# A change to a kernel

A Trainium2 kernel in raw Bass. Each change is traced through the code before it is run; then its result is given, and at the end why.

## The inputs

From the reference program:

~~~python
D_MODEL = 1024
BATCH = 1
SEQ = 512
DEPTH = 2
N_MIXERS = 2
HEAD_DIM = 128
N_MAIN_HEADS = 12
N_MEM_HEADS = 4
N_MEM = 256
INNER = (N_MAIN_HEADS + N_MEM_HEADS) * HEAD_DIM
MAIN_W = N_MAIN_HEADS * HEAD_DIM
MEM_W = N_MEM_HEADS * HEAD_DIM
RET_KEY_DIM = HEAD_DIM // 2
BLOCK_Q = 128
RET_CHUNK = 128
ROPE_BASE = 10000.0
EPS = 1e-6
NEG = -1e30
FOX_IN = 3 * MAIN_W + N_MAIN_HEADS + MEM_W + INNER
RET_IN = 2 * N_MAIN_HEADS * RET_KEY_DIM + MAIN_W + MEM_W + INNER
N_FOX = len(range(0, DEPTH, N_MIXERS))
N_RET = len(range(1, DEPTH, N_MIXERS))
DEPTH_2 = 1
DILATED_PATTERNS = ((128, 1), (512, 4), (2048, 16))
N_GROUPS = len(DILATED_PATTERNS)
HEADS_PER_GROUP = 4
N_HEADS_A = N_GROUPS * HEADS_PER_GROUP
QKV_WIDTH = N_HEADS_A * HEAD_DIM
ATTN_OUT = HEADS_PER_GROUP * HEAD_DIM
CONV_DIM = D_MODEL
CONV_WIDTH = 31
D_FF = 2816
FFN_CONV_WIDTH = 3
N_BUCKETS = 32
MAX_DISTANCE = 2048
IN_WIDTH = 3 * QKV_WIDTH + 2 * CONV_DIM + 2 * D_MODEL
RMS_EPS = 1e-6
LN_EPS = 1e-5
def setup_inputs(seed=0):
    out = dict(first_inputs(seed))
    for name, value in second_inputs(seed + 1).items():
        if name != "x":
            out[name + "_2"] = value
    return out
def setup_inputs(seed=0):
    import zlib
    import numpy as np
    out = dict(_drawn_inputs(seed))
    spreads = {}
    factors = {'mem_norm_g': 8.0, 'b_gate_2': 8.0, 'conv_ln_b_2': 3.381, 'ffn_conv_b_2': 3.38}
    for name, (base, spread) in spreads.items():
        noise = np.random.default_rng([zlib.crc32(name.encode()), seed]).standard_normal(out[name].shape)
        drawn = base * np.exp(spread * noise) if base else spread * noise
        out[name] = __import__('jax').numpy.asarray(drawn.astype(out[name].dtype))
    for name, factor in factors.items():
        out[name] = (out[name] * factor).astype(out[name].dtype)
    return out
~~~

## The kernel

This version passes the check below. Parts that the changes do not touch are left out, as marked.

~~~python
from contextlib import ExitStack
from typing import NamedTuple
import concourse.bass as bass
import numpy as np
from concourse import mybir
F32 = mybir.dt.float32
F32R = mybir.dt.float32r
BF16 = mybir.dt.bfloat16
ALU = mybir.AluOpType
ACT = mybir.ActivationFunctionType
AX = mybir.AxisListType.X
P = 128
S = 512
D = 1024
KC = D // P
NT = S // P
NMEM = 256
MT = NMEM // P
HEADS = 12
# ... lines 20 to 31 left out
JOINED = 4
CONV = 31
FFC = 3
D_FF = 2816
FC = D_FF // P
REACH = 640
BUCKETS = 32
TAPS_GLU, TAPS_DIL = 12, 6
# ... lines 40 to 45 stand in the diff
    nb: int
# ... lines 47 to 54 stand in the diff
        return (self.G + k) % 2
def phases():
    out, B, G = {}, 0, 0
    for name, turns, nb, ng in (
        ("forget", 1, 1, 1), ("fox", HEADS, 4, 4), ("mem0", MEM_HEADS, 4, 4), ("wo0", KC // 2, 4, 2),
        ("ret", HEADS // 2, 6, 6), ("mem1", MEM_HEADS, 4, 4), ("wo1", KC // 2, 4, 2),
        ("glu", KC, 2, 2), ("dil", 1, 9 * JOINED, 9 * JOINED), ("mix", KC, 4, 4),
        ("out", KC // 2, 2, 2), ("up", FC, 2, 2), ("down", KC // 2, 6, 2)):
# ... lines 63 to 69 left out
def build(nc, t, out):
    PH, TOTAL = phases()
    order = list(PH)
    ctx = ExitStack()
    with ctx:
        def sb(name, shape, dt=F32, scope=ctx):
            return scope.enter_context(nc.sbuf_tensor(name, shape, dt))
        def pb(name):
            return ctx.enter_context(nc.psum_tensor(name, [P, 512], F32))
        def sem(name):
            return ctx.enter_context(nc.semaphore(name))
# ... lines 81 to 94 stand in the diff
        sq = sb("sq", [P, S])
# ... lines 96 to 101 left out
        with ExitStack() as begin:
            xin = sb("xin", [P, NT, D], F32, begin)
            memin = sb("memin", [P, MT, D], F32, begin)
            vrows = sb("vrows", [V_ROWS, P], F32, begin)
            dwrows = sb("dwrows", [CONV, D], F32, begin)
# ... lines 107 to 113 stand in the diff
            Oh = sb("Oh", [P, INNER // P, S], F32R, one)
# ... lines 115 to 136 left out
        with ExitStack() as two:
# ... lines 138 to 160 left out
            with ExitStack() as mix:
                Gh = sb("Gh", [P, KC, S], F32R, mix)
                Gl = sb("Gl", [P, KC, S], F32R, mix)
                ya = sb("ya", [P, S], F32, mix)
                mixed = sb("mixed", [P, S], F32, mix)
        with ExitStack() as three:
            Y = sb("Y", [P, KC, S], F32, three)
            with ExitStack() as ending:
# ... lines 169 to 176 stand in the diff
            gw = sb("gw", [P, S], F32, three)
            ff = sb("ff", [P, S], F32, three)
        proj = [pb(f"proj{i}") for i in range(2)]
        A = [pb(f"A{i}") for i in range(4)]
        PV = pb("PV")
# ... lines 182 to 184 left out
        b_dram = nc.dram_tensor("bias_scratch", (HEADS, GROUPS * REACH), F32, kind="Internal").ap()
# ... lines 186 to 192 stand in the diff
        evac = sem("evac")
        in_x, in_mem, in_vec, in_const = sem("in_x"), sem("in_mem"), sem("in_vec"), sem("in_const")
        in_rope, in_bucket, in_c, in_btab = sem("in_rope"), sem("in_bucket"), sem("in_c"), sem("in_btab")
        in_decay = [sem(f"in_decay{e}") for e in range(2)]
        act_turn, sp_turn = sem("act_turn"), sem("sp_turn")
        c_stored, b_stored = sem("c_stored"), sem("b_stored")
        dve_own, act_own = sem("dve_own"), sem("act_own")
        consts, rb_set = sem("consts"), sem("rb_set")
        turned0 = sem("turned0")
        taken0 = sem("taken0")
        mem_sq, mem_rms, mem_scaled, mem_turned, mem_hi, mem_lo = (sem(x) for x in ("mem_sq", "mem_rms", "mem_scaled", "mem_turned", "mem_hi", "mem_lo"))
        b_made, b_out, o_last = sem("b_made"), sem("b_out"), sem("o_last")
        h_hi, h_ready = sem("h_hi"), sem("h_ready")
        sq_ready, sq2_ready, acc_done = sem("sq_ready"), sem("sq2_ready"), sem("acc_done")
        stats, rms_ready, sq2_scaled = sem("stats"), sem("rms_ready"), sem("sq2_scaled")
        f_step, f_act, c_ready = sem("f_step"), sem("f_act"), sem("c_ready")
        scores, maxed, exped, normed = sem("scores"), sem("maxed"), sem("exped"), sem("normed")
        turned, probs_out, pv_done, o_done = sem("turned"), sem("probs_out"), sem("pv_done"), sem("o_done")
        v_turned, v_out, z_tanh, gated = sem("v_turned"), sem("v_out"), sem("z_tanh"), sem("gated")
        r_scores, r_decayed, r_pv, r_ob, r_ms, r_rms, r_out = (sem(x) for x in ("r_scores", "r_decayed", "r_pv", "r_ob", "r_ms", "r_rms", "r_out"))
# ... lines 213 to 216 left out
        d_scores, d_maxed, d_exped, d_normed, d_turned, d_out, d_pv = (sem(x) for x in ("d_scores", "d_maxed", "d_exped", "d_normed", "d_turned", "d_out", "d_pv"))
# ... lines 218 to 224 left out
        def since(eng, s, value):
            if not isinstance(value, int) or value > 0:
                eng.wait_ge(s, value)
        def apart(eng, counter):
            eng.sem_inc(counter, 1)
        class Own:
# ... lines 231 to 237 left out
            def turns(self, first, last, per, i):
                self.start = self.base + self.k
                self.base, self.k, self.per = self.start + (i - first) * per, 0, per
                self.end = self.start + (last - first) * per
# ... lines 242 to 254 left out
        def source(name, i, b):
            if name == "forget":
                return w_fox, 3 * MAIN_W, 0, 8
            if name == "fox":
                return w_fox, i * P + [0, MAIN_W, 2 * MAIN_W, Z_FOX][b], 0, 8
            if name in ("mem0", "mem1"):
                L = int(name[-1])
                main, qm, zz = ((w_fox, QM_FOX, Z_FOX), (w_ret, QM_RET, Z_RET))[L]
                return ((main, i * P + qm, 0, 8), (w_kv[L], i * P, 0, 8), (w_kv[L], i * P + MEM_W, 0, 8),
                        (main, i * P + (zz + MAIN_W), 0, 8))[b]
            if name in ("wo0", "wo1"):
                return w_o[int(name[-1])], i * (2 * P) + (b % 2) * P, 8 * (b // 2), 8
            if name == "ret":
                col = i * (2 * P) + [Z_RET, Z_RET + P, V_RET, V_RET + P][b] if b < 4 else i * P + (b - 4) * HEADS * DK
                return w_ret, col, 0, 8
            if name == "glu":
                return w_win, i * P + (GLU0 + b * D), 0, 8
            if name == "dil":
                j, (g, c) = b // 9, divmod(b % 9, 3)
                return w_win, c * QKV + (g * JOINED + j) * P, 0, 8
            if name == "mix":
                return ((w_win, i * P + GATES0, 0, 8), (w_win, i * P + (GATES0 + D), 0, 8), (w_pw, i * P, 0, 8),
                        (w_ao, i * P, 0, 4))[b]
            if name == "out":
                return w_o2, i * (2 * P) + b * P, 0, 8
            if name == "up":
                return w_up, i * P + b * D_FF, 0, 8
            if name == "down":
                return w_dn, i * (2 * P) + (b // 3) * P, 8 * (b % 3), (8, 8, 6)[b % 3]
# ... lines 284 to 297 stand in the diff
            for i in range(NT):
                sp.dma_start(xin[:, i, :], t["x"][0, i * P:(i + 1) * P, :]).then_inc(in_x, 16)
            load("forget", 0, 0)
            for name in order[1:]:
                if TURNS[name] == 1:
# ... lines 303 to 315 stand in the diff
                    sp.wait_ge(o_dve, x - 3)
                else:
                    sp.wait_ge(o_act, x + 1 if x < 4 else x - 1)
                sp.dma_start(out[0, i * P:(i + 1) * P, h * S:(h + 1) * S],
                             otile[:, i, h * S:(h + 1) * S]).then_inc(stored, 16)
# ... lines 321 to 332 stand in the diff
            pool.dma_start(dwrows[:], t["conv_dw_w_2"][0]).then_inc(in_bucket, 16)
            for c in range(FFC):
                pool.dma_start(ffrows[:, c, :], t["ffn_conv_w_2"][0, c].rearrange("(a p) -> a p", p=P)).then_inc(in_bucket, 16)
            pool.dma_start(ffrows[:, 3, :], t["ffn_conv_b_2"][0].rearrange("(a p) -> a p", p=P)).then_inc(in_bucket, 16)
            pool.memset(rb[:], 1.0).then_inc(rb_set, 1)
# ... lines 338 to 346 stand in the diff
            pool.dma_start(rcos[:], t["c_cos"]).then_inc(in_rope, 16)
            pool.dma_start(rsin[:], t["c_sin"]).then_inc(in_rope, 16)
            def fox_turn(i):
# ... lines 350 to 357 left out
                else:
                    pool.wait_ge(scores, 4 * i)
                    row = c_dram[:, bass.ds(i, 1), :].rearrange("a b n -> a (b n)")
# ... lines 361 to 375 stand in the diff
                for g in range(GROUPS):
                    w = 256 if g == 0 else S
# ... lines 378 to 432 stand in the diff
                own.settle()
                f(dst[:], src[:], ACT.Exp, scale=-0.5).then_inc(rms_ready, 1)
            for x, row, rows in (("norm_g", V_NORM, 16), ("final_norm_g", V_FINAL, 8), ("mem_norm_g", V_MEM, 8),
# ... lines 436 to 440 left out
                v = v.rearrange("a n -> (a n)") if len(v.shape) == 2 else v
# ... lines 442 to 450 stand in the diff
# ... lines 451 to 519 left out
            def ret_square(r):
# ... lines 521 to 523 left out
                f(osq, PV[:], ACT.Square).then_inc(r_ob, 1)
# ... lines 525 to 530 left out
            def ret_swap(i, b):
                ph = PH["ret"]
                act.wait_ge(w_used, ph.n(i, b) + 1)
                src = proj[ph.bank(b)]
                for a in range(4):
                    ins = f(swapped[32 * a:32 * a + 32, :], src[32 * (a ^ 1):32 * (a ^ 1) + 32, :], ACT.Copy)
                ins.then_inc(r_swap, 1)
# ... lines 538 to 562 stand in the diff
                    since(act, r_table, i * 2 + e)
                    f(ztanh[:], z[e][:], ACT.Tanh, scale=0.5).then_inc(r_tanh, 1)
            def wo_step(name, i, kk):
# ... lines 566 to 575 left out
                act.wait_ge(evac, ph.g(i, kk) + 1)
# ... lines 577 to 602 left out
# ... lines 603 to 613 stand in the diff
            with act.Fori(1, MEM_HEADS) as i:
                softmax_turn("mem1", i, i + u, "mem")
# ... lines 616 to 620 left out
# ... lines 621 to 633 stand in the diff
# ... lines 634 to 642 left out
            def d_result(h):
                act.wait_ge(d_pv, NT * (h + 1))
                f(Ah[:, h, :], PV[:], ACT.Copy).then_inc(d_hi, 1)
            def d_vtok(h, g):
                act.wait_ge(d_vturned, GROUPS * h + g + 1)
                f(dv[h % 2][g][:].rearrange("p a b -> p (a b)"), VT[:], ACT.Copy).then_inc(d_v, 1)
# ... lines 649 to 697 left out
            last = JOINED - 1
# ... lines 699 to 718 left out
            def post_square(name, c, k, gi):
                act.wait_ge(evac, gi + 1)
                act.wait_ge(acc_done, k)
# ... lines 722 to 731 stand in the diff
                f(Hh[:, c, :], X[:, c, :], ACT.Identity, scale=vec[:, V_FPRE + c:V_FPRE + c + 1]).then_inc(h_hi, 1)
                since(act, x_sq_used, c - 1)
# ... lines 734 to 738 left out
            def up_last(i):
# ... lines 740 to 742 left out
# ... lines 743 to 752 stand in the diff
                    apart(act, act_turn)
# ... lines 754 to 772 stand in the diff
                act.wait_ge(o_turned, x + 1)
                f(otile[:, i, h * S:(h + 1) * S], piece[x][:], ACT.Copy).then_inc(o_act, 1)
        @block.vector
        def _(dve):
            own = Own(dve, dve_own)
            tt, ts, stt = dve.tensor_tensor, dve.tensor_scalar, dve.scalar_tensor_tensor
            def ch(x, c):
# ... lines 780 to 785 stand in the diff
# ... lines 786 to 790 left out
            ts(vec[:, V_HALFGATE:V_HALFGATE + 16], vec[:, V_BGATE:V_BGATE + 16], 0.5, None, ALU.mult).then_inc(taken0, 1)
            for step in range(KC + 1):
# ... lines 793 to 796 left out
                if step:
                    c = step - 1
                    dve.wait_ge(h_hi, c + 1)
                    stt(Hl[:, c, :], X[:, c, :], vec[:, V_NORM + c:V_NORM + c + 1], Hh[:, c, :].bitcast(F32),
                        ALU.mult, ALU.subtract).then_inc(h_ready, 1)
            dve.wait_ge(rms_ready, 1)
# ... lines 803 to 825 left out
            tt(f_a, f_x, f_a, ALU.subtract).then_inc(f_step, 1)
# ... lines 827 to 829 left out
# ... lines 830 to 836 stand in the diff
# ... lines 837 to 840 left out
                ts(negmax, tops, -1.0, None, ALU.mult).then_inc(maxed, 1)
# ... lines 842 to 923 left out
            def ret_turn(i, before):
                ph = PH["ret"]
                for b in range(2):
                    arrived("ret", i, b)
                    since(dve, r_table, i * 2 + (b - 1))
                    tt(z[b][:], proj[ph.bank(b)][:], rms[:], ALU.mult).then_inc(evac, 1)
                    if b == 0 and before:
                        ret_decay(i * 2 - 2, 0, i - 1)
                arrived("ret", i, 2)
                tt(vT[:], proj[ph.bank(2)][:], rms[:], ALU.mult).then_inc(evac, 1)
                if before:
                    ret_decay(i * 2 - 1, 1, i - 1)
                if before:
                    ret_out(i * 2 - 2, 0)
                arrived("ret", i, 3)
                dve.wait_ge(r_vturned, i * 2 + 1)
                tt(vT[:], proj[ph.bank(3)][:], rms[:], ALU.mult).then_inc(evac, 1)
                if before:
                    ret_out(i * 2 - 1, 1)
                rope(i, 4, q)
                rope(i, 5, k)
                for e in range(2):
                    dve.wait_ge(r_tanh, i * 2 + (e + 1))
                    stt(gate[e][:], ztanh[:], 1.0, z[e][:], ALU.add, ALU.mult).then_inc(r_table, 1)
# ... lines 948 to 995 left out
            dve.wait_ge(rms_ready, 2)
# ... lines 997 to 999 left out
# ... lines 1000 to 1008 stand in the diff
            with dve.Fori(1, MEM_HEADS) as i:
                own.turns(1, MEM_HEADS, 4, i)
# ... lines 1011 to 1017 left out
            dve.wait_ge(rms_ready, 3)
# ... lines 1019 to 1021 left out
            dve.wait_ge(rms_ready, 4)
# ... lines 1023 to 1041 left out
            conv = convolution()
# ... lines 1043 to 1056 stand in the diff
                own.settle()
                stt(cin[:, c, CONV - 1:], ctanh, 1.0, cval, ALU.add, ALU.mult).then_inc(g_in, 1)
                dve.wait_ge(g_in, c + 1)
            def d_soft(h, i):
# ... lines 1061 to 1072 left out
                ts(negmax[:, 0:1], rinv[:, 1:2], -1.0, None, ALU.mult).then_inc(d_maxed, 1)
# ... lines 1074 to 1082 left out
            def layer_norm(b):
# ... lines 1084 to 1095 left out
                if 6 <= b:
                    for c in (2 * b - 12, 2 * b - 11):
                        dve.wait_ge(l_hi, c + 1)
                        stt(Cl[:, c, :], C[:, c, :], 0.5, Ch[:, c, :].bitcast(F32), ALU.mult, ALU.subtract).then_inc(l_lo, 1)
            ph = PH["dil"]
            for h in range(JOINED):
                for b in range(9):
                    g, c = divmod(b, 3)
                    nb = 9 * h + b
                    arrived("dil", 0, nb)
                    src = proj[ph.bank(nb)][:]
                    if c == 0:
                        stt(dq[h % 2][g][:], src, SCALE, rms[:], ALU.mult, ALU.mult).then_inc(evac, 1)
                    elif c == 1:
                        tt(dk[h % 2][g][:, ::-1], src, rms[:], ALU.mult).then_inc(evac, 1)
# ... lines 1111 to 1116 stand in the diff
                    if h < JOINED - 1:
# ... lines 1118 to 1128 left out
            def mix_gate(i, b):
                arrived("mix", i, b)
                tt(mg[:], proj[PH["mix"].bank(b)][:], rms[:], ALU.mult).then_inc(evac, 1)
# ... lines 1132 to 1146 left out
            last = JOINED - 1
# ... lines 1148 to 1204 left out
            dve.wait_ge(rms_ready, 6)
# ... lines 1206 to 1208 left out
            def up_last(i, part):
# ... lines 1210 to 1217 left out
                    stt(ff[:], cg[:], 0.5, cv[:], ALU.mult, ALU.mult).then_inc(u_f, 1)
# ... lines 1219 to 1230 stand in the diff
                    dve.wait_ge(u_conv0, i * 2 + (b + 1))
                    own.mark(stt(dst[:], src[:, 1:1 + S], taps_of(i, 1, b), dst[:], ALU.mult, ALU.add))
                    own.settle()
                    ins = stt(dst[:], src[:, 0:S], taps_of(i, 0, b), dst[:], ALU.mult, ALU.add)
                    if b == 0:
# ... lines 1236 to 1245 stand in the diff
            dve.wait_ge(stats, 4)
            own.mark(dve.memset(acc[:], 0.0))
            own.settle()
            def down_turn(i):
                for b in range(6):
                    if b % 3 == 2:
                        kk = b // 3
# ... lines 1253 to 1261 stand in the diff
                    c = step
# ... lines 1263 to 1269 left out
                dve.tensor_copy(otile[:, i, S:2 * S], piece[NT + i][:]).then_inc(o_dve, 1)
# ... lines 1271 to 1279 stand in the diff
                dst = proj[ph.bank(kk)][:, 0:n]
                ah, al, base = acts
                for c in range(chunks):
                    if each:
                        each(c)
                    xh, xl = ah[:, base + c, 0:n], al[:, base + c, 0:n]
                    mm(dst, whi[s][:, c, :], xh, start=(first and c == 0), stop=False)
                    mm(dst, whi[s][:, c, :], xl, start=False, stop=False)
                    ins = mm(dst, wlo[s][:, c, :], xh, start=False, stop=(last and c == chunks - 1))
                ins.then_inc(w_used, 1)
            H = (Hh, Hl, 0)
# ... lines 1291 to 1293 left out
            pe.transpose(PV[:, 0:V_ROWS], vrows[:], ident[0:V_ROWS, 0:V_ROWS]).then_inc(turned0, 1)
# ... lines 1295 to 1414 left out
            def ret_values(r, e):
                pe.wait_ge(r_decayed, r + 1)
# ... lines 1417 to 1426 left out
            def ret_turn_values(i, e):
                pe.wait_ge(evac, PH["ret"].g(i, 2 + e) + 1)
                since(pe, r_v, i * 2 + e)
# ... lines 1430 to 1460 stand in the diff
                    if u and b == 0:
# ... lines 1462 to 1469 left out
            def statistics(k, bank=VT, source=acc):
                pe.wait_ge(acc_done, k)
                mm(bank[:], mean_d[:], source[:], start=True, stop=True).then_inc(stats, 1)
# ... lines 1473 to 1481 left out
            with pe.Fori(1, KC // 2) as i:
                wo_turn("wo0", i, 0)
# ... lines 1484 to 1493 stand in the diff
            with pe.Fori(1, MEM_HEADS) as i:
                softmax_turn("mem1", i, i + u, "mem")
# ... lines 1496 to 1501 left out
            products("glu", 0, 0, 0, H, each=lambda c: pe.wait_ge(h_ready, 2 * KC + c + 1))
            statistics(2 * KC)
# ... lines 1504 to 1512 stand in the diff
                since(pe, d_out, NT * h + i)
# ... lines 1514 to 1582 left out
            pe.wait_ge(d_lo, JOINED)
            products("mix", 0, 3, 3, (Ah, Al, 0), chunks=JOINED)
            with pe.Fori(1, KC) as i:
                products("mix", i, 0, 0, H)
                products("mix", i, 1, 1, H)
                products("mix", i, 2, 2, (Ch, Cl, 0))
# ... lines 1589 to 1597 stand in the diff
                    pe.wait_ge(rms_ready, 5)
# ... lines 1599 to 1601 left out
# ... lines 1602 to 1619 stand in the diff
# ... lines 1620 to 1653 left out
# ... lines 1654 to 1660 stand in the diff
# ... lines 1661 to 1665 left out
~~~

## The check

Each version is built for the chip and then run in the instruction-level simulator with its race detector on. The run must end, and the outputs must be finite and agree with the reference within bounds. A version can fail by a data race, a semaphore race, a deadlock, NaN or inf, wrong values, a read of memory that it has not written, or a refusal by the build. The simulator fills memory that was never written with NaN and refuses most reads of bytes that still belong to an earlier tile.

## Change 1, to the kernel above

~~~diff
--- before.py
+++ after.py
@@ -40,6 +40,8 @@
 TRI = [0, 512, 896, 1152]
 GELU_C = 0.7978845608028654
 GELU_A = 0.044715
+RING = 4
+HI_AHEAD, LO_AHEAD = 3, 2
 class Phase(NamedTuple):
     B: int
     G: int
@@ -47,8 +49,10 @@
     ng: int
     def n(self, i, b):
         return i * self.nb + (self.B + b)
-    def slot(self, b):
-        return (self.B + b) % 2
+    def place(self, par, b):
+        return par * self.nb + self.B + b
+    def slot(self, par, b):
+        return self.place(par, b) % RING
     def g(self, i, k):
         return i * self.ng + (self.G + k)
     def bank(self, k):
@@ -81,14 +85,15 @@
         X = sb("X", [P, KC, S])
         Hh = sb("Hh", [P, KC, S], F32R)
         Hl = sb("Hl", [P, KC, S], F32R)
-        wraw = [sb(f"wraw{s}", [P, KC, P]) for s in range(2)]
-        whi = [sb(f"whi{s}", [P, KC, P], F32R) for s in range(2)]
-        wlo = [sb(f"wlo{s}", [P, KC, P], F32R) for s in range(2)]
+        whi = [sb(f"whi{s}", [P, KC, P], F32R) for s in range(RING)]
+        with ExitStack() as landing:
+            wraw = [sb(f"wraw{s}", [P, KC, P], F32, landing) for s in range(RING)]
+        wlo = [sb(f"wlo{s}", [P, KC, P], F32R) for s in range(RING)]
         ident = sb("ident", [P, P])
         identb = sb("identb", [P, P], BF16)
         mean_d = sb("mean_d", [P, P])
         vec = sb("vec", [P, V_COLS])
-        dwT = sb("dwT", [P, KC * CONV])
+        dwT = sb("dwT", [P, KC * CONV + 8])
         ffT = sb("ffT", [P, 4 * 2 * FC])
         rms = sb("rms", [P, S])
         acc = sb("acc", [P, S])
@@ -107,7 +112,7 @@
             ffrows = sb("ffrows", [2 * FC, 4, P], F32, begin)
             memsq = sb("memsq", [P, D], F32, begin)
             squared = sb("squared", [P, S], F32, begin)
-            rb = sb("rb", [BUCKETS + 1, HEADS], F32, begin)
+            rb = sb("rb", [BUCKETS + 1, HEADS + 4], F32, begin)[:, 0:HEADS]
             hot = sb("hot", [BUCKETS + 1, GROUPS * REACH], F32, begin)
             bias_rows = sb("bias_rows", [HEADS, GROUPS * REACH], F32, begin)
         with ExitStack() as one:
@@ -169,8 +174,8 @@
                 otile = sb("otile", [P, NT, D], F32, ending)
             Fh = sb("Fh", [P, FC, S], F32R, three)
             Fl = sb("Fl", [P, FC, S], F32R, three)
-            ug = sb("ug", [P, S + FFC - 1], F32, three)
-            uv = sb("uv", [P, S + FFC - 1], F32, three)
+            ug = sb("ug", [P, S + 16], F32, three)
+            uv = sb("uv", [P, S + 16], F32, three)
             cg = sb("cg", [P, S], F32, three)
             cv = sb("cv", [P, S], F32, three)
             gs = sb("gs", [P, S], F32, three)
@@ -186,7 +191,7 @@
         def bias_ap(g, j):
             return bass.AP(b_dram.tensor, (g * JOINED + j) * GROUPS * REACH + g * REACH,
                            [[1, P], [1, 256 if g == 0 else S]])
-        w_landed = [sem(f"w_landed{s}") for s in range(2)]
+        w_landed = [sem(f"w_landed{s}") for s in range(RING)]
         w_hi = sem("w_hi")
         w_lo = sem("w_lo")
         w_used = sem("w_used")
@@ -284,14 +289,16 @@
         TURNS = {"forget": 1, "fox": HEADS, "mem0": MEM_HEADS, "wo0": KC // 2, "ret": HEADS // 2,
                  "mem1": MEM_HEADS, "wo1": KC // 2, "glu": KC, "dil": 1, "mix": KC, "out": KC // 2,
                  "up": FC, "down": KC // 2}
+        def pairs(name):
+            return 1 if PH[name].nb % RING == 0 else 2
         block = ctx.enter_context(nc.Block())
         @block.sync
         def _(sp):
-            def load(name, i, b):
+            def load(name, i, b, par=0):
                 ph = PH[name]
-                n, s = ph.n(i, b), ph.slot(b)
+                n, s = ph.n(i, b), ph.slot(par, b)
                 w, col, row, rows = source(name, i, b)
-                since(sp, w_lo, n - 1)
+                since(sp, w_used, n - (RING - 1))
                 apart(sp, sp_turn)
                 sp.dma_start(wraw[s][:, 0:rows, :], w[:, row:row + rows, bass.ds(col, P)]).then_inc(w_landed[s], 16)
             sp.dma_start(ident[:], t["c_ident"]).then_inc(in_const, 16)
@@ -303,13 +310,18 @@
                     for b in range(PH[name].nb):
                         load(name, 0, b)
                     continue
-                first = 1 if name == "fox" else 0
-                if first:
+                if name == "fox":
                     for b in range(4):
                         load(name, 0, b)
-                with sp.Fori(first, TURNS[name]) as i:
-                    for b in range(PH[name].nb):
-                        load(name, i, b)
+                    with sp.Fori(1, TURNS[name]) as i:
+                        for b in range(4):
+                            load(name, i, b)
+                    continue
+                pars = pairs(name)
+                with sp.Fori(0, TURNS[name] // pars) as h:
+                    for par in range(pars):
+                        for b in range(PH[name].nb):
+                            load(name, h * pars + par, b, par)
             for x in (0, 1, 2, 3, 4, 6, 5, 7):
                 h, i = divmod(x, NT)
                 if x in (4, 5):
@@ -321,12 +333,12 @@
             sp.wait_ge(stored, 16 * 2 * NT)
         @block.gpsimd
         def _(pool):
-            def split(name, i, b):
+            def split(name, i, b, par=0):
                 ph = PH[name]
-                n, s = ph.n(i, b), ph.slot(b)
-                if isinstance(n, int) and n + 2 >= TOTAL:
+                n, s = ph.n(i, b) + LO_AHEAD, (ph.place(par, b) + LO_AHEAD) % RING
+                if isinstance(n, int) and n >= TOTAL:
                     return
-                pool.wait_ge(w_hi, n + 3)
+                pool.wait_ge(w_hi, n + 1)
                 pool.tensor_tensor(wlo[s][:], wraw[s][:], whi[s][:].bitcast(F32), ALU.subtract).then_inc(w_lo, 1)
             pool.wait_ge(in_x, 16 * NT)
             pool.dma_start(memin[:], t["mem"][0].rearrange("(a p) n -> p a n", p=P)).then_inc(in_mem, 16)
@@ -338,9 +350,9 @@
             pool.wait_ge(rb_set, 1)
             pool.dma_start(rb[0:BUCKETS, :], t["rel_bias_2"]).then_inc(in_bucket, 16)
             pool.dma_start(hot[:], t["c_bucket"]).then_inc(in_bucket, 16)
-            for n in range(2):
+            for n in range(LO_AHEAD):
                 pool.wait_ge(w_hi, n + 1)
-                pool.tensor_tensor(wlo[n % 2][:], wraw[n % 2][:], whi[n % 2][:].bitcast(F32), ALU.subtract).then_inc(w_lo, 1)
+                pool.tensor_tensor(wlo[n][:], wraw[n][:], whi[n][:].bitcast(F32), ALU.subtract).then_inc(w_lo, 1)
             split("forget", 0, 0)
             pool.wait_ge(b_out, 4)
             pool.dma_start(b_dram, bias_rows[:]).then_inc(b_stored, 16)
@@ -361,15 +373,13 @@
                 pool.dma_start(crow[:], row).then_inc(in_c, 16)
                 split("fox", i, 2)
                 split("fox", i, 3)
-            def ret_turn(i):
-                first = isinstance(i, int)
+            def ret_turn(i, par):
                 for b in range(6):
-                    split("ret", i, b)
+                    split("ret", i, b, par)
                     if b in (3, 5):
                         e = b // 5
-                        if not first:
-                            pool.wait_ge(r_decayed, 2 * i + (e - 1))
-                        src = t["c_decay"][e] if first else t["c_decay"][bass.ds(2 * i + e, 1)].rearrange("a p n -> (a p) n")
+                        since(pool, r_decayed, 2 * i + (e - 1))
+                        src = t["c_decay"][2 * i + e] if isinstance(i, int) else t["c_decay"][bass.ds(2 * i + e, 1)].rearrange("a p n -> (a p) n")
                         pool.dma_start(decay[e][:], src).then_inc(in_decay[e], 16)
             def biases(j):
                 at = 0
@@ -378,55 +388,52 @@
                     pool.dma_start(btab[:, at:at + w], bias_ap(g, j)).then_inc(in_btab, 16)
                     at += w
             def turns(name):
-                with pool.Fori(0, TURNS[name]) as i:
-                    for b in range(PH[name].nb):
-                        split(name, i, b)
+                if name == "mix":
+                    pool.wait_ge(w_lo, PH[name].B + LO_AHEAD)
+                pars = pairs(name)
+                with pool.Fori(0, TURNS[name] // pars) as h:
+                    for par in range(pars):
+                        for b in range(PH[name].nb):
+                            split(name, h * pars + par, b, par)
             fox_turn(0)
             with pool.Fori(1, HEADS) as i:
                 fox_turn(i)
             turns("mem0")
             turns("wo0")
-            ret_turn(0)
-            with pool.Fori(1, HEADS // 2) as i:
-                ret_turn(i)
-            for name in ("mem1", "wo1", "glu"):
+            ret_turn(0, 0)
+            ret_turn(1, 1)
+            with pool.Fori(1, HEADS // 4) as h:
+                for par in range(2):
+                    ret_turn(h * 2 + par, par)
+            for name in ("mem1", "wo1"):
                 turns(name)
             pool.wait_ge(b_stored, 16)
-            for h in range(JOINED):
-                for b in range(9):
-                    split("dil", 0, 9 * h + b)
-                    if h == 0 and b == 0:
-                        pool.wait_ge(rms_ready, 4)
-                        biases(0)
-                    if h and b == 7:
-                        pool.wait_ge(d_maxed, NT * h)
-                        biases(h)
-            for name in ("mix", "out", "up"):
+            pool.wait_ge(rms_ready, 4)
+            biases(0)
+            for h in range(1, JOINED):
+                pool.wait_ge(d_maxed, NT * h)
+                biases(h)
+            for name in ("mix", "out"):
                 turns(name)
-            with pool.Fori(0, TURNS["down"] - 1) as i:
+            pool.wait_ge(w_lo, PH["down"].B + LO_AHEAD)
+            for i in range(TURNS["down"]):
                 for b in range(6):
-                    split("down", i, b)
-            for b in range(6):
-                split("down", TURNS["down"] - 1, b)
+                    split("down", i, b, i % 2)
         @block.scalar
         def _(act):
             own = Own(act, act_own)
             f = act.activation
-            def split(name, i, b):
+            def split(name, i, b, par=0):
                 ph = PH[name]
-                n, s = ph.n(i, b), ph.slot(b)
-                if isinstance(n, int) and n + 2 >= TOTAL:
+                n, n0 = ph.n(i, b) + HI_AHEAD, ph.place(par, b) + HI_AHEAD
+                if isinstance(n, int) and n >= TOTAL:
                     return
-                m = n + 2
-                act.wait_ge(w_landed[s], landed(ph, i, b))
-                act.wait_ge(w_used, n + 1)
+                s = n0 % RING
+                act.wait_ge(w_landed[s], landed(ph, i, n0, par))
+                since(act, w_used, n - (RING - 1))
                 f(whi[s][:], wraw[s][:], ACT.Copy).then_inc(w_hi, 1)
-            def landed(ph, i, b):
-                n0 = ph.B + b + 2
-                if isinstance(i, int):
-                    return 16 * ((ph.n(i, b) + 2) // 2 + 1)
-                assert ph.nb % 2 == 0
-                return i * (8 * ph.nb) + 16 * (n0 // 2 + 1)
+            def landed(ph, i, n0, par):
+                return (i - par) * (16 * ph.nb // RING) + 16 * (n0 // RING + 1)
             def rms_of(src, dst, k, ready=stats):
                 act.wait_ge(ready, k)
                 own.mark(f(src[:], src[:], ACT.Ln, bias=EPS))
@@ -442,9 +449,9 @@
                 act.dma_start(vrows[row:row + rows, :], v.rearrange("(a p) -> a p", p=P)).then_inc(in_vec, 16)
             act.dma_start(forget_b, t["fox_b_f"].rearrange("a h -> h a")).then_inc(in_vec, 16)
             act.dma_start(maskf, t["c_mask"]).then_inc(in_const, 16)
-            for n in range(2):
-                act.wait_ge(w_landed[n % 2], 16)
-                f(whi[n % 2][:], wraw[n % 2][:], ACT.Copy).then_inc(w_hi, 1)
+            for n in range(HI_AHEAD):
+                act.wait_ge(w_landed[n], 16)
+                f(whi[n][:], wraw[n][:], ACT.Copy).then_inc(w_hi, 1)
             act.wait_ge(in_const, 32)
             f(identb[:], ident[:], ACT.Copy)
             f(maskb[:], maskf, ACT.Copy).then_inc(consts, 1)
@@ -538,25 +545,25 @@
             def ret_vtok(r, e):
                 act.wait_ge(r_vturned, r + 1)
                 f(vtok[e][:].rearrange("p a b -> p (a b)"), VT[:], ACT.Copy).then_inc(r_v, 1)
-            def ret_turn(i, before):
-                split("ret", i, 0)
-                split("ret", i, 1)
+            def ret_turn(i, before, par):
+                split("ret", i, 0, par)
+                split("ret", i, 1, par)
                 if before:
                     ret_square(i * 2 - 2)
-                split("ret", i, 2)
+                split("ret", i, 2, par)
                 if before:
                     ret_rms(i * 2 - 2, VT)
-                split("ret", i, 3)
+                split("ret", i, 3, par)
                 ret_vtok(i * 2, 0)
                 if before:
                     ret_square(i * 2 - 1)
-                split("ret", i, 4)
+                split("ret", i, 4, par)
                 ret_vtok(i * 2 + 1, 1)
                 if before:
                     ret_rms(i * 2 - 1, A[3])
                 since(act, r_roped, i * 2)
                 ret_swap(i, 4)
-                split("ret", i, 5)
+                split("ret", i, 5, par)
                 act.wait_ge(r_roped, i * 2 + 1)
                 ret_swap(i, 5)
                 for e in range(2):
@@ -603,11 +610,12 @@
             with act.Fori(1, KC // 2) as i:
                 wo_turn("wo0", i, 0)
             rms_of(VT, rms, 1)
-            ret_turn(0, False)
-            ret_turn(1, True)
-            with act.Fori(2, HEADS // 2) as i:
-                own.turns(2, HEADS // 2, 2, i)
-                ret_turn(i, True)
+            ret_turn(0, False, 0)
+            ret_turn(1, True, 1)
+            with act.Fori(1, HEADS // 4) as h:
+                own.turns(1, HEADS // 4, 4, h)
+                for par in range(2):
+                    ret_turn(h * 2 + par, True, par)
             own.after()
             u = HEADS + MEM_HEADS
             softmax_turn("mem1", 0, u, "ret")
@@ -621,13 +629,14 @@
             own.settle()
             f(rms1[:], VT[:], ACT.Exp, scale=-0.5).then_inc(rms_ready, 1)
             rms_of(VT, rms, 3)
-            def glu_turn(i):
-                split("glu", i, 0)
-                split("glu", i, 1)
+            def glu_turn(i, par):
+                split("glu", i, 0, par)
+                split("glu", i, 1, par)
                 act.wait_ge(evac, PH["glu"].g(i, 1) + 1)
                 f(ctanh, cgate, ACT.Tanh, scale=0.5).then_inc(g_tanh, 1)
-            with act.Fori(0, KC) as i:
-                glu_turn(i)
+            with act.Fori(0, KC // 2) as h:
+                for par in range(2):
+                    glu_turn(h * 2 + par, par)
             def d_exp(h, i):
                 w = 2 * P * (i + 1) + (P if i == 0 else 2 * P)
                 act.wait_ge(d_maxed, NT * h + i + 1)
@@ -722,10 +731,12 @@
                 apart(act, act_turn)
                 yc_ = Y[:, c, :] if isinstance(c, int) else Y[:, bass.ds(c, 1), :].rearrange("p a n -> p (a n)")
                 f(sq[:], yc_, ACT.Square).then_inc(sq_ready, 1)
-            with act.Fori(0, KC // 2) as i:
-                for b in range(2):
-                    split("out", i, b)
-                    post_square("out", i * 2 + b, i * 2 + (2 * KC + b), PH["out"].g(i, b))
+            with act.Fori(0, KC // 4) as h:
+                for par in range(2):
+                    i = h * 2 + par
+                    for b in range(2):
+                        split("out", i, b, par)
+                        post_square("out", i * 2 + b, i * 2 + (2 * KC + b), PH["out"].g(i, b))
             rms_of(VT, rms, 4)
             for c in range(KC):
                 act.wait_ge(x_done, KC + c + 1)
@@ -743,10 +754,10 @@
                 apart(act, act_turn)
                 f(Fh[:, i, :] if isinstance(i, int) else Fh[:, bass.ds(i, 1), :].rearrange("p a n -> p (a n)"),
                   ff[:], ACT.Copy).then_inc(u_hi, 1)
-            def up_turn(i, before):
+            def up_turn(i, before, par):
                 ph = PH["up"]
                 for b, (src, dst) in enumerate(((ug, cg), (uv, cv))):
-                    split("up", i, b)
+                    split("up", i, b, par)
                     if before and b == 0:
                         up_last(i - 1)
                     act.wait_ge(evac, ph.g(i, b) + 1)
@@ -754,19 +765,20 @@
                     f(dst[:], src[:, FFC - 1:FFC - 1 + S], ACT.Identity, scale=taps_of(i, 2, b), bias=taps_of(i, 3, b)).then_inc(u_conv0, 1)
                 act.wait_ge(u_gate, i + 1)
                 f(gs[:], cg[:], ACT.Square).then_inc(u_sq, 1)
-            up_turn(0, False)
-            with act.Fori(1, FC) as i:
-                up_turn(i, True)
+            up_turn(0, False, 0)
+            up_turn(1, True, 1)
+            with act.Fori(1, FC // 2) as h:
+                for par in range(2):
+                    up_turn(h * 2 + par, True, par)
             up_last(FC - 1)
             def down_turn(i):
                 for b in range(6):
-                    split("down", i, b)
+                    split("down", i, b, i % 2)
                     if b % 3 == 2:
                         kk = b // 3
                         post_square("down", i * 2 + kk, i * 2 + (3 * KC + kk), PH["down"].g(i, kk))
-            with act.Fori(0, KC // 2 - 1) as i:
+            for i in range(KC // 2):
                 down_turn(i)
-            down_turn(KC // 2 - 1)
             rms_of(VT, rms, 5)
             for x in (0, 1, 2, 3, 6, 7):
                 h, i = divmod(x, NT)
@@ -780,6 +792,11 @@
                 return x[:, c, :] if isinstance(c, int) else x[:, bass.ds(c, 1), :].rearrange("p a n -> p (a n)")
             def arrived(name, i, b):
                 dve.wait_ge(w_used, PH[name].n(i, b) + 1)
+            def split(name, i, b, par=0):
+                ph = PH[name]
+                n, s = ph.n(i, b) + LO_AHEAD, (ph.place(par, b) + LO_AHEAD) % RING
+                dve.wait_ge(w_hi, n + 1)
+                tt(wlo[s][:], wraw[s][:], whi[s][:].bitcast(F32), ALU.subtract).then_inc(w_lo, 1)
             dve.memset(mean_d[:], 1.0 / D)
             own.mark(dve.memset(acc[:], 1.0))
             own.settle()
@@ -830,7 +847,7 @@
             dve.wait_ge(b_stored, 16)
             stt(c_lo, f_b, -1.0, c_hi.bitcast(F32), ALU.mult, ALU.subtract).then_inc(c_ready, 1)
             dve.wait_ge(turned0, 2 + KC)
-            ts(dwT[:], PV[:, 0:KC * CONV], 0.5, None, ALU.mult)
+            ts(dwT[:, 0:KC * CONV], PV[:, 0:KC * CONV], 0.5, None, ALU.mult)
             dve.tensor_copy(ffT[:], PV[:, 256:256 + 8 * FC]).then_inc(taken0, 1)
             def softmax(u, widths, at):
                 for i in range(NT):
@@ -1000,9 +1017,10 @@
             own.settle()
             ret_turn(0, False)
             ret_turn(1, True)
-            with dve.Fori(2, HEADS // 2) as i:
-                own.turns(2, HEADS // 2, 8, i)
-                ret_turn(i, True)
+            with dve.Fori(1, HEADS // 4) as h:
+                own.turns(1, HEADS // 4, 16, h)
+                for par in range(2):
+                    ret_turn(h * 2 + par, True)
             own.after()
             u = HEADS + MEM_HEADS
             softmax_turn("mem1", 0, u, "ret", 0)
@@ -1043,14 +1061,17 @@
             def taps(n):
                 for _ in range(n):
                     next(conv, None)
+            dve.wait_ge(w_lo, PH["glu"].B + LO_AHEAD)
             for c in range(KC):
                 ph = PH["glu"]
                 arrived("glu", c, 0)
                 tt(cval, proj[ph.bank(0)][:], rms[:], ALU.mult).then_inc(evac, 1)
+                split("glu", c, 0, c % 2)
                 if c:
                     taps(TAPS_GLU // 2)
                 arrived("glu", c, 1)
                 tt(cgate, proj[ph.bank(1)][:], rms[:], ALU.mult).then_inc(evac, 1)
+                split("glu", c, 1, c % 2)
                 if c:
                     taps(TAPS_GLU // 2)
                 dve.wait_ge(g_tanh, c + 1)
@@ -1111,6 +1132,7 @@
                     else:
                         since(dve, d_vturned, GROUPS * h + g)
                         tt(dvT[:, ::-1], src, rms[:], ALU.mult).then_inc(evac, 1)
+                    split("dil", 0, nb)
                     busy = h and b % 2 == 0 and b < 8
                     if busy:
                         d_soft(h - 1, b // 2)
@@ -1219,12 +1241,13 @@
                 else:
                     dve.wait_ge(u_hi, i + 1)
                     tt(ch(Fl, i), ff[:], ch(Fh, i).bitcast(F32), ALU.subtract).then_inc(u_lo, 1)
-            def up_turn(i, before):
+            def up_turn(i, before, par):
                 ph = PH["up"]
                 own.settle()
                 for b, (src, dst) in enumerate(((ug, cg), (uv, cv))):
                     arrived("up", i, b)
                     tt(src[:, FFC - 1:FFC - 1 + S], proj[ph.bank(b)][:], rms[:], ALU.mult).then_inc(evac, 1)
+                    split("up", i, b, par)
                     if before:
                         up_last(i - 1, b)
                 for b, (src, dst) in enumerate(((ug, cg), (uv, cv))):
@@ -1236,10 +1259,13 @@
                         ins.then_inc(u_gate, 1)
                     else:
                         own.mark(ins)
-            up_turn(0, False)
-            with dve.Fori(1, FC) as i:
-                own.turns(1, FC, 5, i)
-                up_turn(i, True)
+            dve.wait_ge(w_lo, PH["up"].B + LO_AHEAD)
+            up_turn(0, False, 0)
+            up_turn(1, True, 1)
+            with dve.Fori(1, FC // 2) as h:
+                own.turns(1, FC // 2, 10, h)
+                for par in range(2):
+                    up_turn(h * 2 + par, True, par)
             own.after()
             up_last(FC - 1, 0)
             up_last(FC - 1, 1)
@@ -1253,9 +1279,8 @@
                         arrived("down", i, b)
                         dve.tensor_copy(ch(Y, i * 2 + kk), proj[PH["down"].bank(kk)][:]).then_inc(evac, 1)
                         add_square(i * 2 + (3 * KC + kk + 1))
-            with dve.Fori(0, KC // 2 - 1) as i:
+            for i in range(KC // 2):
                 down_turn(i)
-            down_turn(KC // 2 - 1)
             dve.wait_ge(rms_ready, 7)
             for step in range(KC + 1):
                 if step < KC:
@@ -1271,9 +1296,9 @@
         @block.tensor
         def _(pe):
             mm = pe.matmul
-            def products(name, i, b, kk, acts, n=S, first=True, last=True, chunks=KC, each=None):
+            def products(name, i, b, kk, acts, n=S, first=True, last=True, chunks=KC, each=None, par=0):
                 ph = PH[name]
-                s = ph.slot(b)
+                s = ph.slot(par, b)
                 if first:
                     since(pe, evac, ph.g(i, kk) - 1)
                 pe.wait_ge(w_lo, ph.n(i, b) + 1)
@@ -1430,31 +1455,31 @@
                 for j in range(NT):
                     ins = pe.transpose(VT[:, j * P:(j + 1) * P], vT[:, j * P:(j + 1) * P], ident[:])
                 ins.then_inc(r_vturned, 1)
-            def ret_turn(i, before):
+            def ret_turn(i, before, par):
                 if before:
-                    products("ret", i, 0, 0, H)
+                    products("ret", i, 0, 0, H, par=par)
                 else:
-                    products("ret", i, 0, 0, H, each=lambda c: pe.wait_ge(h_ready, KC + c + 1))
+                    products("ret", i, 0, 0, H, par=par, each=lambda c: pe.wait_ge(h_ready, KC + c + 1))
                     statistics(KC)
                 if before:
                     ret_scores(i * 2 - 2, 0, i - 1)
-                products("ret", i, 1, 1, H)
+                products("ret", i, 1, 1, H, par=par)
                 if before:
                     ret_values(i * 2 - 2, 0)
-                products("ret", i, 2, 2, H)
+                products("ret", i, 2, 2, H, par=par)
                 if before:
                     ret_mean(i * 2 - 2, VT)
                     ret_scores(i * 2 - 1, 1, i - 1)
-                products("ret", i, 3, 3, H)
+                products("ret", i, 3, 3, H, par=par)
                 if before:
                     ret_values(i * 2 - 1, 1)
                     pe.wait_ge(r_rms, i * 2 - 1)
                 ret_turn_values(i, 0)
-                products("ret", i, 4, 4, H)
+                products("ret", i, 4, 4, H, par=par)
                 if before:
                     ret_mean(i * 2 - 1, A[3])
                 ret_turn_values(i, 1)
-                products("ret", i, 5, 5, H)
+                products("ret", i, 5, 5, H, par=par)
             def wo_turn(name, i, u):
                 for b in range(2):
                     products(name, i, b, b, (Oh, Ol, 0), last=False)
@@ -1484,10 +1509,11 @@
             pe.wait_ge(v_out, HEADS + MEM_HEADS)
             pe.wait_ge(probs_out, HEADS + MEM_HEADS)
             pe.wait_ge(o_done, HEADS + MEM_HEADS)
-            ret_turn(0, False)
-            ret_turn(1, True)
-            with pe.Fori(2, HEADS // 2) as i:
-                ret_turn(i, True)
+            ret_turn(0, False, 0)
+            ret_turn(1, True, 1)
+            with pe.Fori(1, HEADS // 4) as h:
+                for par in range(2):
+                    ret_turn(h * 2 + par, True, par)
             u = HEADS + MEM_HEADS
             softmax_turn("mem1", 0, u, "ret")
             pe.wait_ge(r_rms, HEADS)
@@ -1504,9 +1530,12 @@
             products("glu", 0, 1, 1, H)
             pe.wait_ge(sq2_scaled, 1)
             statistics(2 * KC, VT, acc2)
-            with pe.Fori(1, KC) as i:
-                for b in range(2):
-                    products("glu", i, b, b, H)
+            for b in range(2):
+                products("glu", 1, b, b, H, par=1)
+            with pe.Fori(1, KC // 2) as h:
+                for par in range(2):
+                    for b in range(2):
+                        products("glu", h * 2 + par, b, b, H, par=par)
             def d_score(h, i):
                 a = h % 2
                 since(pe, evac, PH["dil"].g(0, 9 * h + 7) + 1)
@@ -1589,9 +1618,12 @@
                 products("mix", i, 3, 3, (Ah, Al, 0), chunks=JOINED)
             products("out", 0, 0, 0, (Gh, Gl, 0), each=lambda c: pe.wait_ge(m_lo, c + 1))
             products("out", 0, 1, 1, (Gh, Gl, 0))
-            with pe.Fori(1, KC // 2) as i:
-                for b in range(2):
-                    products("out", i, b, b, (Gh, Gl, 0))
+            for b in range(2):
+                products("out", 1, b, b, (Gh, Gl, 0), par=1)
+            with pe.Fori(1, KC // 4) as h:
+                for par in range(2):
+                    for b in range(2):
+                        products("out", h * 2 + par, b, b, (Gh, Gl, 0), par=par)
             statistics(3 * KC)
             def square_and_split(c):
                 if c == 0:
@@ -1602,18 +1634,20 @@
                 pe.wait_ge(h_ready, 3 * KC + c + 1)
             products("up", 0, 0, 0, H, each=square_and_split)
             products("up", 0, 1, 1, H)
-            with pe.Fori(1, FC) as i:
-                for b in range(2):
-                    products("up", i, b, b, H)
+            for b in range(2):
+                products("up", 1, b, b, H, par=1)
+            with pe.Fori(1, FC // 2) as h:
+                for par in range(2):
+                    for b in range(2):
+                        products("up", h * 2 + par, b, b, H, par=par)
             def down_turn(i):
                 for b in range(6):
                     kk, x = divmod(b, 3)
                     if b < 3:
                         pe.wait_ge(u_lo, min(8 * (x + 1), FC))
-                    products("down", i, b, kk, (Fh, Fl, 8 * x), first=(x == 0), last=(x == 2), chunks=(8, 8, 6)[x])
-            with pe.Fori(0, KC // 2 - 1) as i:
+                    products("down", i, b, kk, (Fh, Fl, 8 * x), first=(x == 0), last=(x == 2), chunks=(8, 8, 6)[x], par=i % 2)
+            for i in range(KC // 2):
                 down_turn(i)
-            down_turn(KC // 2 - 1)
             statistics(4 * KC)
             for x in range(2 * NT):
                 h, i = divmod(x, NT)
@@ -1654,7 +1688,7 @@
 def kernel(**inputs):
     import concourse.bacc as bacc
     from concourse.bass_utils import run_bass_kernel_spmd
-    nc = bacc.Bacc("TRN2", target_bir_lowering=False, num_devices=1)
+    nc = bacc.Bacc("TRN2", target_bir_lowering=False, num_devices=1, dynamic_dma_scratch_size=8192)
     arrays, t = {}, {}
     for name, a in [(n, inputs[n]) for n in _INS] + list(tables().items()):
         arrays[name] = np.ascontiguousarray(a)
~~~

### Trace

1. Hunks, in order.
- RING=4, HI_AHEAD=3, LO_AHEAD=2. `place` and `slot` take the turn parity.
- `whi` becomes four slots. `wraw` is entered in a scope `landing` that closes at once, and `wlo` is entered next.
- `dwT`, `ug`, `uv` and `rb` are padded. `w_landed` becomes four semaphores.
- SP: `load` waits on `w_used`, and loops go by pairs.
- Pool: `split` by parity, decay loads, biases moved, glu/dil/up splits removed, down unrolled.
- ACT: `split` three ahead, `landed` rewritten, ret/glu/out/up loops by pairs.
- DVE: new `split` in glu, dil and up; `own.turns` counts; a `dwT` slice.
- PE: `par` passed to `products`.
- Scratch size 8192.

2. Numbering. With `n = i*nb + B + b`, the printed turns give B: forget 0, fox 1, mem0 49, wo0 65, ret 81, mem1 117, wo1 133, glu 149, dil 165, mix 201, out 233, up 241, down 285; TOTAL is 309. Slots must equal n mod 4. Phases with nb 4 or 36 repeat each turn. Those with nb 6 or 2 repeat every two turns (12 and 4). `pairs` gives 2 there, and turn counts 6, 8, 4, 22, 4 are even. Up turn 21, b=1: n=284, slot 0; `place(1,1)`=244, slot 0. PE, SP and the splitters agree.

3. Is the closed scope a fault? `with ExitStack() as landing:` frees 4×4096 B before `wlo` takes 4×4096 B, so on a stack allocator `wlo[s]` sits on `wraw[s]`. The split `tt(wlo[s][:], wraw[s][:], whi[s]..., ALU.subtract)` then works in place, element on element, at equal offsets. ACT's read of `wraw[s]` precedes it, since the split waits `w_hi >= n+1`. PE waits `w_lo >= n+1`. The next load of that slot, n+4, waits `w_used >= n+1`, so product n has finished reading `wlo`. The overlay is ordered in both directions.

4. ACT's split of block m waits `w_used >= m-3`, so product m-4 has left `whi[s]`. First: m=3 skips the wait and asks `w_landed[3] >= 16`, block 3's load. Middle: ret i=3, par=1, b=2: n0=81+6+2+3=92, slot 0; landed = 2*24+16*24 = 432. The true block is 81+18+2+3=104, the 27th in slot 0, and 27*16=432. Last: down i=3, b=2: block 308, n0=299... recomputing, n0 = 285+6+2+3 = 296, slot 0; landed = 2*24+16*75 = 1248, and block 308 is the 78th in slot 0, 78*16=1248. Two loads of one slot are never in flight together, which meets the Trainium skill's DMA page warning about sharing a semaphore.

5. Partial loads: `rows` is 6 in down b%3==2 and 4 in mix b=3, yet the split copies eight chunks. The unloaded chunks now hold an old in-place remainder. It is written, finite, and ordered before ACT's read through `w_used`. `products` reads only `chunks` of it. No effect.

6. `w_lo` now has two incrementing engines: can a PE wait be met by the wrong one? Pool through wo1 makes blocks up to 150, count 151; DVE waits `PH["glu"].B + 2` = 151. DVE through dil ends at block 202, count 203; Pool's mix waits 203. Pool through out ends at 242, count 243; DVE's up waits 243. DVE's up ends at 286, count 287; Pool's down waits 287. Each handover is a full wait.

7. Can DVE block itself? Split at block n needs `w_hi >= n+3`, which ACT supplies at its split n-1. Glu c=0, b=1: ACT's split (0,0) precedes its evac wait. Up (i,1): ACT's `split("up", i, 0)` comes before `up_last(i-1)`. Up (i+1,0): ACT's split (i,1) follows an `up_last(i-1)` whose DVE part is issued in turn i. PE's product n needs DVE's split n-2, issued right after the evac which bank reuse already requires. In dil, ACT's placement is left out; the requirement is one block behind DVE, and its remaining waits cannot be checked here. No cycle shows.

8. Pool biases. `biases(0)` used to follow the dil split at block 165, which waited `w_hi >= 168`; it now follows `b_stored` and `rms_ready >= 4`, so `btab` may be written during glu. Could it overlay a buffer live in glu? Its allocation line is left out. The former waits did not order DVE's last `stt(cin..., ctanh, 1.0, cval, ...)` either: ACT's split at 165 waited for product 165, whose evac wait covers glu turn 7's first evacuation, and it stood behind ACT's own evac wait for that turn's second one; neither covers that `stt`. An overlay on `ctanh` or `cval` would therefore have raced before. A `cgate` overlay is not excluded by that argument, and nothing printed shows one. Later `biases(h)` keep `d_maxed >= 4h`, and Pool feeds nothing that dil needs apart from `btab`.

9. Pool decay: i=0 gives -1 and 0, both skipped by `since`. i=1 asks `r_decayed >= 1` then 2, freeing `decay[0]` and `decay[1]`. i=5 asks 9 and 10. Correct.

10. `own.turns`: ACT ret (1,3,4) totals 8, as 4 trips of 2 did. DVE ret 2*16=32 equals 4*8. Up 10*10 plus a peeled turn 1 equals 21*5. The peeled PE turns (glu 1, out 1, up 1) use par=1. Trips cover each turn once.

11. Padding. `ts(dwT[:, 0:KC * CONV], PV[:, 0:KC * CONV], ...)` keeps equal shapes, 248 columns. `ug` and `uv` are indexed by explicit ranges up to 514 of 528. `rb` is a slice of 12 of 16 columns; the memset and the DMA write those 12. The extra columns are not read by any printed line.

12. Operands: the new DVE split takes fp32 SBUF inputs on 128 partitions from partition 0, which is legal and in one quadrant. Space: weights go from 24576 to 32768 B, +8192; the scratch setting is 8192, half the 16 KiB carveout in the Trainium skill's SBUF page. The pads add 32 B, and 112 B in scope three. The total cannot be formed. The smaller ring must still hold Pool's descriptors; the Trainium skill does not give that count.

13. Weighing: slots, landing counts, handovers and in-place order all close. The riskiest new access is the in-place write of `wlo[s]` over `wraw[s]`, closed by `wait_ge(w_hi, n + 1)` and `since(sp, w_used, n - (RING - 1))`. The earlier `btab` load and the space limit remain as small doubts. The forecast is a pass.

Verdict before the run: it passes the check (chance of passing: 80 in 100).

### Result

The version read memory that it had not written, or went out of bounds.

~~~text
RuntimeError: Attempt to read data for sbuf tensor wraw0 (id: 13) accessed memory that's potentially conflicting with
  - wlo0 (line 80, 
~~~

## Trying a fix

The message, cut after "(line 80,", refuses a read through `wraw0` where `wlo0` holds the bytes. Step 5 saw the short loads but judged them harmless. `wlo[s]` overlays `wraw[s]`, and `source` loads four of eight chunks for mix b=3. Block 204 is the first such block, in slot 0: its load reclaims chunks 0 to 3, while 4 to 7 keep block 200's `wlo0` values. ACT's full `Copy` then likely reads these through `wraw0`. The landing-scope line exposed the old full-width reads. Down b=2 and b=5 repeat the slip with six chunks. The repair tried here reads only loaded chunks in both splits; w_ao has no more rows to load. ACT splits block 287 from up turn 21, so that pair needs peeling.

~~~diff
--- before.py
+++ after.py
@@ -292,4 +292,13 @@
         def pairs(name):
             return 1 if PH[name].nb % RING == 0 else 2
+        def rows_ahead(name, i, b, ahead):
+            k = b + ahead
+            if name == "mix" and k == 3:
+                return JOINED
+            if name == "down" and k % 3 == 2:
+                return FC - 2 * KC
+            if name == "up" and isinstance(i, int) and i == FC - 1 and k == 4:
+                return FC - 2 * KC
+            return KC
         block = ctx.enter_context(nc.Block())
         @block.sync
@@ -340,5 +349,7 @@
                     return
                 pool.wait_ge(w_hi, n + 1)
-                pool.tensor_tensor(wlo[s][:], wraw[s][:], whi[s][:].bitcast(F32), ALU.subtract).then_inc(w_lo, 1)
+                rows = rows_ahead(name, i, b, LO_AHEAD)
+                pool.tensor_tensor(wlo[s][:, 0:rows, :], wraw[s][:, 0:rows, :], whi[s][:, 0:rows, :].bitcast(F32),
+                                   ALU.subtract).then_inc(w_lo, 1)
             pool.wait_ge(in_x, 16 * NT)
             pool.dma_start(memin[:], t["mem"][0].rearrange("(a p) n -> p a n", p=P)).then_inc(in_mem, 16)
@@ -432,5 +443,6 @@
                 act.wait_ge(w_landed[s], landed(ph, i, n0, par))
                 since(act, w_used, n - (RING - 1))
-                f(whi[s][:], wraw[s][:], ACT.Copy).then_inc(w_hi, 1)
+                rows = rows_ahead(name, i, b, HI_AHEAD)
+                f(whi[s][:, 0:rows, :], wraw[s][:, 0:rows, :], ACT.Copy).then_inc(w_hi, 1)
             def landed(ph, i, n0, par):
                 return (i - par) * (16 * ph.nb // RING) + 16 * (n0 // RING + 1)
@@ -768,7 +780,9 @@
             up_turn(0, False, 0)
             up_turn(1, True, 1)
-            with act.Fori(1, FC // 2) as h:
+            with act.Fori(1, FC // 2 - 1) as h:
                 for par in range(2):
                     up_turn(h * 2 + par, True, par)
+            for par in range(2):
+                up_turn(FC - 2 + par, True, par)
             up_last(FC - 1)
             def down_turn(i):
~~~

Mix b=3 is split over four chunks and each short down block over six, the same counts that `products` uses, so no split reads chunks left by `wlo`. Every increment and wait stays; the peeled up turns 20 and 21 keep their numbers. The risks are a refusal of the in-place overlay itself, the number of chunks in a left-out call, and a race near `btab` that the early stop hid. The block-204 arithmetic outweighs them. Chance of passing: 77 in 100.

The patched version passed the check.

The pass bears out that the full-width reads in the splits were the fault; the printed part of the message names neither the block nor the reader, and ACT's calls of `split` for mix are among the left-out lines, so block 204 and ACT's `Copy` stay likely. No hunk was tested alone, and the patched version was not run on a chip. The patch cures the fault: the splits no longer read unloaded chunks. It gives up one trip of ACT's up loop, now unrolled. DVE's splits need no mending, since their blocks have eight chunks each.

## Why change 1 failed

The deciding rule is the check's own: a read of bytes that still belong to another tile is in most cases refused, even if they are written, finite and never used. In the passing kernel `wraw` shared no bytes with `wlo`, so the unloaded chunks held `wraw`'s own older data.

By the code only the checker objects: `products` keeps PE off the stale chunks, and the loads and splits are ordered (chip run: not run).

The trace in hindsight. Step 5 stood on the fault and closed it: "It is written, finite, and ordered before ACT's read through `w_used`... No effect." It tested whether the bytes had been written and whether PE used the result, and assumed that was enough. Step 3 had just established that `wlo[s]` is written over `wraw[s]`. Putting the partial load `wraw[s][:, 0:rows, :]` beside the whole-tile read `wraw[s][:]` would have shown chunks read under a name that no longer owned them.

Step 3's ordering is sound but says nothing of ownership after a partial load. Step 13's list of what closes holds but leaves out the partial loads, so its forecast of a pass falls with step 5. The block numbers, landing counts and handovers recount correctly. Step 12 omits `rb`'s extra 16 bytes, which decides nothing. The `btab` and space doubts were only doubts: the patched version leaves those lines unchanged, and it passed the check.

To carry over. When a change overlays two tiles and reuses them in a ring, compare the extent of every write that reclaims a tile with the extent of every later read under that name, partial loads first. Written, ordered and unused bytes can still be refused by this check if the other tile wrote them last.
